# A change to a kernel

A Trainium2 kernel in raw Bass. Each change is traced through the code before it is run; then its result is given, and at the end why.

## The inputs

From the reference program:

~~~python
D_MODEL = 1024
BATCH = 1
SEQ = 1024
DEPTH = 1
DEC_BATCH = 8
DEC_SEQ = 1
PAST_LEN = 8192
PAGE_SIZE = 128
EPS = 1e-6
D_S5 = D_MODEL // 2
S5_GROUP_CH = 16
S5_GROUPS = D_S5 // S5_GROUP_CH
S5_STATE = 64
D_LRU = D_MODEL // 2
LRU_HEADS = 8
LRU_BW = D_LRU // LRU_HEADS
CONV_W = 4
LRU_C = 8.0
PEER_HEADS = 8
PEER_DQ = 256
PEER_DK = PEER_DQ // 2
N_KEYS = 128
N_EXPERTS = N_KEYS * N_KEYS
PEER_TOPK = 16
PEER_BLOCK = 128
D_IN = D_S5 + 2 * D_LRU + 2 * D_MODEL
SPLITS = (D_S5, D_S5 + D_LRU, D_S5 + 2 * D_LRU, D_S5 + 2 * D_LRU + D_MODEL)
kernel_name = "hybrid_s5_rglru_peer_step"
~~~

The reference program's inputs, by name, type and shape:

~~~text
x_prompt: float32 [1, 1024, 1024]
x_sample: float32 [8, 1, 1024]
state_s5_re: float32 [1, 8, 32, 64]
state_s5_im: float32 [1, 8, 32, 64]
state_lru_h: float32 [1, 8, 512]
state_conv: float32 [1, 8, 3, 512]
w_in: float32 [1, 1024, 3584]
s5_lam_re: float32 [1, 32, 64]
s5_lam_im: float32 [1, 32, 64]
s5_log_dt: float32 [1, 32]
s5_b_re: float32 [1, 32, 64, 16]
s5_b_im: float32 [1, 32, 64, 16]
s5_c_re: float32 [1, 32, 16, 64]
s5_c_im: float32 [1, 32, 16, 64]
s5_d: float32 [1, 512]
s5_w_glu: float32 [1, 512, 512]
s5_b_glu: float32 [1, 512]
conv_w: float32 [1, 4, 512]
conv_b: float32 [1, 512]
lru_w_a: float32 [1, 8, 64, 64]
lru_b_a: float32 [1, 8, 64]
lru_w_x: float32 [1, 8, 64, 64]
lru_b_x: float32 [1, 8, 64]
lru_lam: float32 [1, 8, 64]
w_proj_a: float32 [1, 512, 1024]
w_proj_b: float32 [1, 512, 1024]
w_out: float32 [1, 1024, 1024]
norm_mix: float32 [1, 1024]
norm_ffn: float32 [1, 1024]
peer_w_q: float32 [1, 1024, 2048]
peer_keys: float32 [1, 8, 2, 128, 128]
peer_u: float32 [1, 16384, 1024]
peer_v: float32 [1, 16384, 1024]
norm_final: float32 [1024]
~~~

## The kernel

This version passes the check below. Parts that the changes do not touch are left out, as marked.

~~~python
from contextlib import ExitStack
import numpy as np
import concourse.bass as bass
from concourse import mybir
F32 = mybir.dt.float32
U32 = mybir.dt.uint32
I32 = mybir.dt.int32
ALU = mybir.AluOpType
ACT = mybir.ActivationFunctionType
AX = mybir.AxisListType.X
P = 128
D = 1024
KT = D // P
SEQ = 1024
NS = 8
TOK = SEQ + NS
TILES = SEQ // P
C = 256
CH = SEQ // C
N = C + NS
# ... lines 21 to 23 left out
QT = DB // P
SJ = 16
CONV = 4
HEADS = 8
TOPK = 16
NKEY = 128
RING = 4
SLOTS = 28 + 4 + 8 + 8 + 16
NEG = -3.0e38
# ... lines 33 to 42 left out
SLOT = 2 * HEADS * TOPK
UV = 9
# ... lines 45 to 51 left out
U_MIX0, U_OUT0, U_Q0, U_MIX1, U_OUT1, U_Q1, UNITS0 = 36, 44, 52, 56, 64, 72, 88
SLOTS0 = UNITS0 - 4
TRUNK = 28
# ... lines 55 to 192 left out
def build(nc, i_, o_):
    with ExitStack() as ctx:
        ARENA = 56784
        arena = ctx.enter_context(nc.sbuf_tensor("arena", [P, ARENA], F32))
        psum = ctx.enter_context(nc.psum_tensor("psum", [P, 8, 512], F32))
        hn_dram = nc.dram_tensor("hn_scratch", (NS, D), F32, kind="Internal").ap()
        s8_dram = nc.dram_tensor("s8_scratch", (NS, HEADS, 2 * NKEY), F32, kind="Internal").ap()
        def sem(name):
            return ctx.enter_context(nc.semaphore(name))
        T = Arena(arena)
# ... lines 203 to 215 left out
        hT = [hT_all[:, 0:KT * columns(c)].rearrange("p (a b) -> p a b", a=KT) for c in range(CH)]
# ... lines 217 to 220 left out
        uS = T.take(QT, N)
        xl = Arena(arena, gb_at).take(QT, N + CONV - 1)
        xc = T.take(QT, N)
        gy = T.take(QT, N)
# ... lines 225 to 241 left out
        ident = T.take(P)
# ... lines 243 to 266 left out
        S = Arena(arena, s5_at)
# ... lines 268 to 291 left out
        R = Arena(arena, T.at)
        uvring = R.take(UV, 2 * D)
# ... lines 294 to 296 left out
        GLU_AT, MIX_AT, LATER_AT = 6 * D, 8 * D, 16 * D
# ... lines 298 to 303 left out
        idxn = R.take(2 * HEADS, TOPK, dt=U32)
        gn = R.take(2 * HEADS, TOPK)
# ... lines 306 to 318 left out
        sS = xc.rearrange("p a b -> p (a b)")[:, 0:4 * NKEY].rearrange("p (a b) -> p a b", a=4)
        nfs = hT_all[:, 0:D]
        ss = R.take(3)
        iota = R.take(16)
        assert R.at <= ARENA, R.at
        K = Arena(arena, s5_at)
        sM = K.take(4, NKEY)
        oh = K.take(4, 256)
        cd, cd2 = oh[:, 0:2], oh[:, 2:4]
        sv = K.take(4, 16)
        ct, esh, en = K.take(2, 16), K.take(2, 16), K.take(2, 16)
        esum, ersum = K.take(2), K.take(2)
        si = K.take(4, 16, dt=U32)
        pos = K.take(2, 16, dt=U32)
        ab = K.take(2, 2, 16, dt=U32)
        iab = K.take(4, 16)
        sample_of, head_of = K.take(NS), K.take(HEADS)
        spread_i, spread_g = K.take(NS, TOPK), K.take(NS, TOPK)
# ... lines 337 to 350 left out
        tok_in = sem("tok_in")
# ... lines 352 to 359 left out
        unit = sem("unit")
# ... lines 361 to 366 left out
        h_ok = sem("h_ok")
        y_mm = sem("y_mm")
        z_ok = sem("z_ok")
        smp_in, smp_mm = sem("smp_in"), sem("smp_mm")
        a_ok = sem("a_ok")
        glu_mm, glu_ev, a0_ok = sem("glu_mm"), sem("glu_ev"), sem("a0_ok")
        mix_ok = sem("mix_ok")
        x2_ok = sem("x2_ok")
        sq2_ok, ms2_ok, rt2_ok = sem("sq2_ok"), sem("ms2_ok"), sem("rt2_ok")
        hn_ok = sem("hn_ok")
# ... lines 377 to 382 stand in the diff
        st_out = sem("st_out")
        key0_in = sem("key0_in")
        uv_in = [sem(f"uv_in{k}") for k in range(UV)]
        u_used = sem("u_used")
        v_pe = sem("v_pe")
        v_dve = sem("v_dve")
        w_ok, dg_ok = sem("w_ok"), sem("dg_ok")
        second_ok = sem("second_ok")
        fin_in = sem("fin_in")
        sum_ok, add_ok = sem("sum_ok"), sem("add_ok")
# ... lines 393 to 401 left out
        PB = [psum[:, 0, :], psum[:, 1, :]]
        SB = [psum[:, 2, :], psum[:, 3, :]]
        YB = [psum[:, 4, :], psum[:, 5, :]]
        OUTB = [PB, YB, SB]
        MIXB = [SB, YB]
# ... lines 407 to 412 left out
        x2T = PVf
        x2_at = [acc[0], x_tok[:, 0], x_tok[:, 1]]
# ... lines 415 to 418 left out
        def sample_out(part):
            return SB[part // 2][32 * part:32 * part + NS, 256 * (part % 2):256 * (part % 2) + 256]
# ... lines 421 to 428 left out
        def _(sp):
            for half, landed in ((0, x0_in), (1, x_in)):
                cols = slice(KT // 2 * C * half, KT // 2 * C * half + KT // 2 * C)
                sp.dma_start(hT_all[:, cols], i_["xT"][:, cols]).then_inc(landed, 16)
# ... lines 433 to 441 left out
            def slot_free(c, l):
                if home(c, l) is None:
                    at = RINGED[c].index(l) - RING
                    before = c if at >= 0 else c - 1
                    sp.wait_ge(unit, units(before) + slot_unit(before, RINGED[before][at]) + 1)
# ... lines 447 to 456 left out
            def load_x(c, last):
# ... lines 458 to 460 left out
                sp.dma_start(acc[0], i_["x_tok"][c * C:c * C + P, :]).then_inc(tok_in, 16)
                sp.dma_start(x_tok[:, 0], i_["x_tok"][c * C + P:c * C + 2 * P, :]).then_inc(tok_in, 16)
                if last:
                    sp.dma_start(x_tok[0:NS, 1], i_["x_tok"][SEQ:TOK, :]).then_inc(tok_in, 16)
            def next_columns(c):
                at, n = KT * C * (c + 1), KT * columns(c + 1)
                sp.wait_ge(x2_ok, 4 * (c + 1))
# ... lines 468 to 472 left out
            def first_chunk():
                for l in range(RING, SLOTS0):
                    if l == 68:
                        sp.wait_ge(unit, U_MIX1 + KT)
# ... lines 477 to 487 left out
            def chunk(c, last):
                for l in range(SLOTS):
                    if l == 52:
                        if last:
                            sp.wait_ge(x2_ok, 4 * (c + 1) + 2)
# ... lines 493 to 497 left out
                    if l >= 48 and l % 4 == 0:
                        pair = (l - 48) // 4
                        if pair == 0:
                            sp.wait_ge(unit, units(c) + U_OUT)
# ... lines 502 to 528 left out
        def _(pool):
            pool.memset(ident, 0.0).then_inc(cz, 1)
# ... lines 531 to 533 left out
            pool.affine_select(out=ident, in_=ident, compare_op=ALU.not_equal, fill=1.0, base=0,
# ... lines 535 to 538 left out
            for out, pattern, base, mult in ((tau[:, 0:TA], [[2 * TB, TA]], 0, 0), (tau[:, TA:TA + TB], [[2, TB]], 2, 0),
                                             (tau[:, TA + TB:NT], [[1, 1]], 1, 0),
                                             (iota, [[1, 16]], 0, 0), (mk, [[-16, NS]], 0, 1)):
                pool.iota(out, pattern, base=base, channel_multiplier=mult,
                          allow_small_or_imprecise_dtypes=True).then_inc(const_ok, 1)
            def gather(r, column):
                pool.indirect_dma_start(uvring[:, r], None, i_["uv"],
                                        bass.IndirectOffsetOnAxis(column, 0)).then_inc(uv_in[r], 16)
            def gather_to(at, column):
                before = at - UV
                if sample_place(0) <= before < sample_place(HEADS):
                    pool.wait_ge(vs_pe, before - sample_place(0) + 1)
                elif before >= 0:
                    i = before - (HEADS if before >= sample_place(HEADS) else 0)
                    if on_dve(i):
                        pool.wait_ge(v_dve, dve_slots(0, i) + 1)
                    else:
                        pool.wait_ge(v_pe, pe_slots(0, i) + 1)
# ... lines 557 to 566 stand in the diff
                    elif c == 0 and i * 2 * D == LATER_AT:
                        pool.wait_ge(unit, U_OUT1 + 2)
                    gather_to(place(c, i), flat(idxn)[:, i:i + 1])
            for c in range(CH - 1):
                gathers(c, 0, SLOT)
            c = CH - 1
            gathers(c, 0, SA)
            pool.wait_ge(turn_ok, 1)
            for h in range(HEADS):
                gather_to(sample_place(h), iS[:, h:h + 1])
            gathers(c, SA, SLOT)
        @block.scalar
        def _(act):
            def af(out, in_, f, **kw):
                return nc.scalar.activation(out, in_, f, **kw)
            def norm_squares(c, n, half):
                if half == (0 if c else 1):
                    act.wait_ge(x_in, 16 * (c + 1))
                    need(act, hn_ok, 2 * c)
                ks = slice(KT // 2 * half, KT // 2 * half + KT // 2)
                af(ga[:, ks, 0:n], hT[c][:, ks, 0:n], ACT.Square).then_inc(sq_ok, 1)
# ... lines 588 to 590 left out
            def weigh(c, b):
                r = b % DOTS
                act.wait_ge(u_used, SLOT * c + PAIR * (b + 1))
                af(ac[:, r], dots_[:, r], ACT.Gelu_apprx_tanh)
                act.drain()
                for k in range(PAIR):
                    i = PAIR * b + k
                    ins = af(wt[:, r, k:k + 1], ac[:, r, k:k + 1], ACT.Copy, scale=flat(gn)[:, i:i + 1])
                if on_dve(SLOT * c + i):
# ... lines 600 to 602 left out
                for k in range(PAIR):
                    if not on_dve(SLOT * c + PAIR * b + k):
                        ins = af(dg[:, PAIR * (b % 2) + k], ident2, ACT.Copy, scale=wt[:, r, k:k + 1])
                ins.then_inc(dg_ok, 1)
            def weigh_last():
                c, b, i = CH - 1, BC - 1, SLOT - PAIR
                r = b % DOTS
                act.wait_ge(u_used, SLOT * c + i + 1)
                af(ac[:, r, 0:1], dots_[:, r, 0:1], ACT.Gelu_apprx_tanh)
                act.drain()
                af(wt[:, r, 0:1], ac[:, r, 0:1], ACT.Copy, scale=flat(gn)[:, i:i + 1])
# ... lines 614 to 616 left out
                act.wait_ge(u_used, SLOT * c + i + 2)
                af(ac[:, r, 1:2], dots_[:, r, 1:2], ACT.Gelu_apprx_tanh)
                act.drain()
                af(wt[:, r, 1:2], ac[:, r, 1:2], ACT.Copy, scale=flat(gn)[:, i + 1:i + 2]).then_inc(w_ok, 1)
                af(rt2, ones[:, 0:1], ACT.Sqrt)
            def batches(c, lo, hi, prev):
                for s in range(lo, hi):
# ... lines 624 to 632 left out
                    elif stage == 4 and (fc, t) == (CH - 1, 1):
                        rows = o_["y_prompt"][fc * C + t * P:fc * C + t * P + P, :]
                        for half in range(2):
                            cols = slice(512 * half, 512 * half + 512)
                            act.wait_ge(yo_ok, 2 * CH + half)
                            act.dma_start(rows[:, cols], acc[t][:, cols]).then_inc(y_out[t], 16)
# ... lines 639 to 678 left out
            def soft(n, rows, tiles):
                act.wait_ge(cs_ok, n + 1)
                for t in range(tiles):
                    ins = af(en[0:rows, t], esh[0:rows, t], ACT.Exp, accum_out=esum[0:rows, t:t + 1])
                ins.then_inc(exp_ok, 1)
            def square_sum(c, t, rn, junk):
                act.wait_ge(x2_ok, 4 * c + 2 * t + 2)
                af(junk[0:rn], x2_at[t][0:rn], ACT.Square, accum_out=ss[0:rn, t:t + 1])
                act.drain()
            def first_lists(upto):
                def query(u, h, s, dst):
                    act.wait_ge(unit, u + 1)
                    af(dst, PB[s][:, 0:dst.shape[1]], ACT.Copy).then_inc(evac, 1)
                def scores(n, lists_, src):
                    act.wait_ge(s_mm, n + 1)
                    at = 0
                    if n < HEADS:
                        if n == 0:
                            act.wait_ge(root_ok, 1)
                        af(flat(sS[:, 0:2]), src[:, 0:2 * NKEY], ACT.Copy, scale=ss[:, 0:1])
                        at = 2
                    if lists_ > at:
                        af(flat(sS[:, at:lists_]), src[:, at * NKEY:lists_ * NKEY], ACT.Copy)
                    act.drain()
                    act.sem_inc(s_ev, 1)
                def root(n, t):
                    act.wait_ge(ms2_ok, n + 1)
                    af(ss[:, t:t + 1], ss[:, t:t + 1], ACT.Sqrt)
                    act.drain()
                    act.sem_inc(rt2_ok, 1)
                def columns_of(n, t, banks):
                    act.wait_ge(tr_ok, n + 1)
                    af(gb[:, :, P * t:P * t + P], banks.rearrange("p a (k b) -> p (a k) b", b=P), ACT.Copy)
                    act.drain()
                    act.sem_inc(tr_ev, 1)
                def glu(q, n, cols):
                    act.wait_ge(glu_mm, n + 1)
# ... lines 716 to 732 stand in the diff
                        soft(0, P, 1)
                    scores(h, 2, PV[:, h])
                upto(OLD + 3)
                soft(1, P, 1)
                upto(OLD + 4)
                square_sum(0, 1, P, flat(ga)[:, D:2 * D])
                act.sem_inc(sq2_ok, 1)
                root(1, 1)
                upto(OLD + 5)
                columns_of(1, 1, psum[:, 4:6])
                for h in range(2, HEADS):
                    for s in range(2):
# ... lines 745 to 747 left out
                        elif (h, s) == (6, 1):
# ... lines 749 to 766 left out
            def chunk(c, last):
# ... lines 768 to 775 left out
                for q in range(2 if first else 0, QT):
                    upto(at_in(U_U + q) + 1)
                    act.wait_ge(unit, units(c) + U_U + q + 1)
                    ins = af(halves(uS[:, q, 0:C]), parities(PB[q % 2][:, 0:C]), ACT.Copy)
                    if last:
                        ins = af(uS[:, q, C:N], PB[q % 2][:, C:N], ACT.Copy)
# ... lines 782 to 785 left out
                if last:
                    act.drain()
                    for r in range(4):
                        rows = slice(32 * r, 32 * r + 32)
                        af(uDiag[rows, :, NS * r:NS * r + NS], uS[rows, :, C:N], ACT.Copy).then_inc(smp_in, 1)
                act.wait_ge(halo_ok, c + 1)
                af(xl[:, :, 0:CONV - 1], halo, ACT.Copy)
                for q in range(QT):
                    upto(at_in(U_XL + q) + 1)
                    act.wait_ge(unit, units(c) + U_XL + q + 1)
                    af(xl[:, q, CONV - 1:CONV - 1 + n], PB[q % 2][:, 0:n], ACT.Copy).then_inc(evac, 1)
                for q in range(QT):
# ... lines 798 to 800 left out
                    act.wait_ge(unit, units(c) + U_YL + q + 1)
                    af(gy[:, q, 0:n], PB[q % 2][:, 0:n], ACT.Gelu_apprx_tanh).then_inc(evac, 1)
# ... lines 803 to 815 left out
                def mixing_gate(m):
                    u = ga_unit(c, m)
                    act.wait_ge(unit, units(c) + u + 1)
# ... lines 819 to 821 left out
                    af(dst, PB[u % 2][:, 0:n], ACT.Tanh, scale=0.5).then_inc(evac, 1)
                for q in range(QT):
# ... lines 824 to 826 left out
                    for s, dst in ((0, rT), (1, iT)):
                        u = gate_unit(c, q, s)
                        act.wait_ge(unit, units(c) + u + 1)
# ... lines 830 to 861 left out
                for q in range(QT):
                    act.wait_ge(unit, units(c) + U_GLU + q + 1)
                    af(rT[:, q, 0:n], PB[q % 2][:, 0:n], ACT.Tanh, scale=0.5, bias=bglu[:, q:q + 1]).then_inc(evac, 1)
# ... lines 865 to 867 left out
                act.sem_inc(sq2_ok, 1)
# ... lines 869 to 874 left out
                act.sem_inc(rt2_ok, 1)
                upto(AT_TR)
                act.wait_ge(tr_ok, c + 2)
# ... lines 878 to 882 left out
                act.sem_inc(tr_ev, 1)
                for h in range(HEADS):
                    for s in range(2):
# ... lines 886 to 890 left out
                        act.wait_ge(unit, units(c) + U_Q + 2 * h + s + 1)
                        af(qT[:, s, 0:n], PB[s][:, 0:n], ACT.Copy).then_inc(evac, 1)
# ... lines 893 to 903 left out
                    act.sem_inc(s_ev, 1)
# ... lines 905 to 909 left out
                if last:
                    act.wait_ge(s8_out, 16 * HEADS)
                    act.dma_start(flat(sS[0:NS * HEADS, 0:2]), s8_dram.rearrange("t h k -> (t h) k")).then_inc(s8_in, 16)
            act.sem_inc(sum_ok, 1)
# ... lines 914 to 919 left out
            for k in range(KT):
                af(raw[:, k], hT[0][:, k], ACT.Copy, scale=nmix[:, k:k + 1]).then_inc(raw_in, 1)
            norm_root(0, C)
            for q in range(2):
                act.wait_ge(raw_ok, q + 1)
                act.sem_inc(evac, 1)
# ... lines 926 to 941 left out
        def _(dve):
            V = nc.vector
            def tt(out, a, b, op):
                return V.tensor_tensor(out, a, b, op)
            def ts(out, a, s1, s2=None, op0=ALU.mult, op1=ALU.add):
                if s2 is None:
                    return V.tensor_scalar(out, a, s1, None, op0)
                return V.tensor_scalar(out, a, s1, s2, op0, op1)
            def stt(out, a, s1, b, op0=ALU.mult, op1=ALU.add):
                return V.scalar_tensor_tensor(out=out, in0=a, scalar=s1, in1=b, op0=op0, op1=op1)
# ... lines 952 to 955 left out
            def norm_mean(c, n):
                dve.wait_ge(ss_ok, c + 1)
                ts(rstd[:, 0:n], SB[0][:, 0:n], 1.0 / D, EPS).then_inc(ms_ok, 1)
# ... lines 959 to 962 left out
            def norm_scale(c, n, ks):
                for k in ks:
                    stt(hT[c][:, k, 0:n], hT[c][:, k, 0:n], nmix[:, k:k + 1], rstd[:, 0:n], ALU.mult, ALU.mult).then_inc(hT_ok, 1)
# ... lines 966 to 991 left out
            def first_units(q):
                dve.wait_ge(unit, U_U + q + 1)
                tt(halves(uS[:, q, 0:C]), parities(PB[q % 2][:, 0:C]), parities(rstd[:, 0:C]), ALU.mult).then_inc(raw_ok, 1)
# ... lines 995 to 1006 left out
            dve.sem_inc(set_a, 1)
# ... lines 1008 to 1032 left out
            dve.sem_inc(set_a, 1)
# ... lines 1034 to 1091 left out
            dve.sem_inc(bp_ok, 1)
# ... lines 1093 to 1112 left out
            def c_tables():
# ... lines 1114 to 1124 left out
                dve.sem_inc(s5_ok, 1)
# ... lines 1126 to 1145 left out
            def conv(c, q, last):
# ... lines 1147 to 1157 left out
                dve.sem_inc(conv_ok, 1)
            def s5(c, jp):
# ... lines 1160 to 1206 left out
                dve.sem_inc(h_ok, 1)
                yield
            def lru(c, q, last):
# ... lines 1210 to 1230 left out
                dve.sem_inc(lru_ok, 1)
                yield
            def topk(n, rows, tiles, weights, experts):
                K2 = 2 * tiles
                src, M, O = sS[0:rows, 0:K2], sM[0:rows, 0:K2], oh[0:rows, 0:K2]
                SV, SI, IA = sv[0:rows, 0:K2], si[0:rows, 0:K2], iab[0:rows, 0:K2]
                X1, X2, CT, PO = cd[0:rows, 0:tiles], cd2[0:rows, 0:tiles], ct[0:rows, 0:tiles], pos[0:rows, 0:tiles]
                A, EN, RS = ab[0:rows, 0:tiles], en[0:rows, 0:tiles], ersum[0:rows, 0:tiles]
                best, rest = slice(0, 8), slice(8, 16)
                for k in range(K2):
                    V.max(SV[:, k, best], src[:, k])
                dve.drain()
                for k in range(K2):
                    V.match_replace(M[:, k], SV[:, k, best], src[:, k], NEG)
                dve.drain()
                yield
                for k in range(K2):
                    V.max_index(SI[:, k, best], SV[:, k, best], src[:, k])
                for k in range(K2):
                    V.max(SV[:, k, rest], M[:, k])
                dve.drain()
                yield
                for k in range(K2):
                    V.max_index(SI[:, k, rest], SV[:, k, rest], M[:, k])
                S4 = SV.rearrange("p (t s) n -> p t s n", s=2)
                tt(X1.rearrange("p t (a b) -> p t a b", a=16), S4[:, :, 0].unsqueeze(3).to_broadcast([rows, tiles, 16, 16]),
                   S4[:, :, 1].unsqueeze(2).to_broadcast([rows, tiles, 16, 16]), ALU.add)
                dve.drain()
                for t in range(tiles):
                    V.max(CT[:, t, best], X1[:, t])
                dve.drain()
                yield
                for t in range(tiles):
                    V.max_index(PO[:, t, best], CT[:, t, best], X1[:, t])
                    V.match_replace(X2[:, t], CT[:, t, best], X1[:, t], NEG)
                dve.drain()
                for t in range(tiles):
                    V.max(CT[:, t, rest], X2[:, t])
                dve.drain()
                tt(esh[0:rows, 0:tiles], CT, CT[:, :, 0:1].to_broadcast([rows, tiles, 16]), ALU.subtract).then_inc(cs_ok, 1)
                yield
                for t in range(tiles):
                    V.max_index(PO[:, t, rest], CT[:, t, rest], X2[:, t])
                dve.drain()
                ts(A[:, :, 0], PO, 4, None, ALU.logical_shift_right)
                ts(A[:, :, 1], PO, 15, None, ALU.bitwise_and)
                dve.drain()
                O4 = O.rearrange("p k (a b) -> p k a b", a=16)
                tt(O4, A.rearrange("p t s n -> p (t s) n").unsqueeze(3).to_broadcast([rows, K2, 16, 16]),
                   iota[0:rows].unsqueeze(1).unsqueeze(1).to_broadcast([rows, K2, 16, 16]), ALU.is_equal)
                dve.drain()
                yield
                tt(O4, O4, SI.unsqueeze(2).to_broadcast([rows, K2, 16, 16]), ALU.mult)
                dve.drain()
                V.reduce_sum(IA, O4, AX)
                dve.wait_ge(exp_ok, n + 1)
                V.reciprocal(RS, esum[0:rows, 0:tiles])
                dve.drain()
                for t in range(tiles):
                    ts(weights(t), EN[:, t], RS[:, t:t + 1])
# ... lines 1291 to 1296 stand in the diff
                return stt(acc[1], uvring[:, place(c, i) % UV, D:2 * D], wt[:, (BC - 1) % DOTS, PAIR - 1:PAIR], acc[1])
            def add_sums(c, t):
                dve.drain()
                dve.wait_ge(v_pe, pe_slots(c, SLOT // 2 * (t + 1)))
                tt(acc[t][:, 0:512], PV[:, 0], acc[t][:, 0:512], ALU.add)
                for r, o in zip((0, HP), TURNED[1]):
                    v = acc[t][r:r + HP, 512:D]
                    ins = tt(v, PV[o:o + HP, 1], v, ALU.add)
                if (c, t) == (CH - 1, 1):
                    dve.drain()
                    ins = last_row()
                ins.then_inc(add_ok, 1)
            def mean_square(c, t):
                dve.wait_ge(sum_ok, 2 * c + t + 2)
                ts(ss2, ss2, 1.0 / D, EPS).then_inc(fm_ok, 1)
            def scale_y(c, t):
                dve.wait_ge(fr_ok, 2 * c + t + 1)
                V.reciprocal(rt2, rt2)
# ... lines 1315 to 1321 left out
                for cols in [slice(0, D)] if (c, t) != (CH - 1, 1) else [slice(0, 512), slice(512, D)]:
                    stt(acc[t][:, cols], acc[t][:, cols], rt2[:, 0:1], weights[:, cols], ALU.mult, ALU.mult).then_inc(yo_ok, 1)
            def dots(c, b):
                for k in range(PAIR):
# ... lines 1326 to 1328 left out
                    u = uvring[:, at % UV, 0:D]
                    V.tensor_tensor_reduce(out=u, in0=u, in1=hn[i // (SLOT // 2)], scale=1.0, scalar=0.0, op0=ALU.mult,
                                           op1=ALU.add, accum_out=dots_[:, b % DOTS, k:k + 1]).then_inc(u_used, 1)
            def row(c, b):
                i = PAIR * b + PAIR - 1
                if on_dve(SLOT * c + i) and (c, b) != (CH - 1, BC - 1):
                    t = i // (SLOT // 2)
                    dve.drain()
                    dve.wait_ge(w_ok, dve_slots(c, i) + 1)
                    stt(acc[t], uvring[:, place(c, i) % UV, D:2 * D], wt[:, b % DOTS, PAIR - 1:PAIR], acc[t]).then_inc(v_dve, 1)
            def batches(c, lo, hi, prev):
                for s in range(lo, hi):
# ... lines 1341 to 1343 left out
                    elif stage == 2:
                        mean_square(fc, t)
                    elif stage == 3:
# ... lines 1347 to 1353 left out
                    elif s == 0 and prev is not None:
                        row(prev, BC - 1)
                    yield
            def spread_lists():
                rows = slice(0, NS * HEADS)
                blocks = ident[rows, 0:NS * HEADS]
                V.reduce_sum(sample_of[rows], blocks.rearrange("p (t h) -> p t h", h=HEADS), AX)
                V.reduce_sum(head_of[rows], blocks.rearrange("p (t h) -> p h t", h=HEADS), AX)
                dve.drain()
                for dst, src in ((spread_i, i8), (spread_g, g8)):
                    tt(dst[rows], src[rows].unsqueeze(1).to_broadcast([NS * HEADS, NS, TOPK]),
                       sample_of[rows].unsqueeze(2).to_broadcast([NS * HEADS, NS, TOPK]), ALU.mult)
                dve.drain()
                dve.sem_inc(i8_ok, 1)
            def turned_lists():
# ... lines 1369 to 1372 left out
                dve.sem_inc(turn_ok, 1)
            def sample():
                dve.wait_ge(hnS_in, 16 * NS)
                for h in range(HEADS):
                    at = sample_place(h)
                    dve.wait_ge(uv_in[at % UV], 16 * (at // UV + 1))
                    u = uvring[:, at % UV, 0:D]
# ... lines 1380 to 1384 left out
            def sample_mean():
                dve.wait_ge(sums_ok, 1)
                ts(ss[0:NS, 0:1], ss[0:NS, 0:1], 1.0 / D, EPS).then_inc(fms_ok, 1)
            def sample_scale():
                dve.wait_ge(frs_ok, 1)
                V.reciprocal(ss[0:NS, 1:2], ss[0:NS, 1:2])
                dve.drain()
                dve.wait_ge(nfs_in, 16)
                stt(x_tok[0:NS, 1], x_tok[0:NS, 1], ss[0:NS, 1:2], nfs[0:NS], ALU.mult, ALU.mult).then_inc(yos_ok, 1)
            def mix(c, m, u, cols, bank):
                dve.wait_ge(unit, u + 1)
                A, B2 = ga[:, m, cols], gb[:, m, cols]
                n = cols.stop - cols.start
                stt(A, A, 1.0, bank[0][:, 0:n], ALU.add, ALU.mult)
# ... lines 1399 to 1404 stand in the diff
                        v = x2_at[t][0:rn, 256 * part:256 * part + 256]
                        ins = stt(v, sample_out(part), 0.5, v, ALU.mult, ALU.add)
                        if part % 2:
# ... lines 1408 to 1415 stand in the diff
                    ts(ss[:, t:t + 1], ss[:, t:t + 1], 1.0 / D, EPS)
                    dve.drain()
                    dve.sem_inc(ms2_ok, 1)
                def root_inverse(n, t):
                    dve.wait_ge(rt2_ok, n + 1)
                    V.reciprocal(ss[:, t:t + 1], ss[:, t:t + 1])
                    dve.drain()
                    dve.sem_inc(root_ok, 1)
                def scale(n, t):
                    dve.wait_ge(nf_ok, n + 1)
                    stt(hn_at[t], x2_at[t], ss[:, t:t + 1], PBf, ALU.mult, ALU.mult).then_inc(hn_ok, 1)
                def gated(q, n, cols, done):
                    dve.wait_ge(glu_ev, n + 1)
                    stt(uS[:, q, cols], rT[:, q, cols], 1.0, yS[:, q, cols], ALU.add, ALU.mult).then_inc(done, 1)
                early, late = slice(0, P), slice(P, C)
                for q in range(QT):
# ... lines 1432 to 1453 stand in the diff
                dve.wait_ge(s_ev, 2)
                upto(OLD + 1)
                for piece, _ in enumerate(topk(1, P, 1, lambda t: gn[:, 1], lambda t: idxn[:, 1])):
                    if piece == 1:
                        upto(OLD + 2)
                    elif piece == 3:
                        upto(OLD + 3)
                dve.sem_inc(idx_ok, 1)
                upto(OLD + 4)
                dve.wait_ge(unit, U_OUT1 + KT)
                residual(1, P, PB)
                mean(1, 1)
                root_inverse(1, 1)
                scale(1, 1)
                for h in range(2, HEADS + 1):
                    upto(at0_q(h))
                    dve.wait_ge(s_ev, h + 1)
                    if h < HEADS:
                        rounds = topk(h, P, 2, lambda t, h=h: gn[:, HEADS * t + h], lambda t, h=h: idxn[:, HEADS * t + h])
                    else:
                        rounds = topk(h, P, 2, lambda t: gn[:, HEADS + t], lambda t: idxn[:, HEADS + t])
                    for piece, _ in enumerate(rounds):
                        if (h, piece) == (5, 1):
                            norm_mean(1, C)
                        elif (h, piece) == (5, 4):
                            norm_root_inverse(1, C)
                        elif (h, piece) in ((5, 5), (6, 0), (6, 1), (6, 2)):
# ... lines 1481 to 1484 left out
                    dve.sem_inc(idx_ok, 1)
                upto(end(0))
            def chunk(c, last):
# ... lines 1488 to 1519 left out
                for q in range(QT):
                    dve.wait_ge(evac, evacs(c) + U_GLU + q + 1)
                    stt(uS[:, q, 0:n], rT[:, q, 0:n], 1.0, yS[:, q, 0:n], ALU.add, ALU.mult).then_inc(a_ok, 1)
# ... lines 1523 to 1526 left out
                dve.wait_ge(unit, units(c) + U_Q)
                dve.wait_ge(tok_in, 16 * (2 * (c + 1) + (1 if last else 0)))
# ... lines 1529 to 1531 left out
                dve.wait_ge(sq2_ok, c + 2)
# ... lines 1533 to 1535 left out
                dve.sem_inc(ms2_ok, 1)
# ... lines 1537 to 1542 left out
                for t, rn, r0 in rows_of(last):
                    stt(hn_at[t][0:rn], x2_at[t][0:rn], ss[0:rn, t:t + 1], PBf[0:rn], ALU.mult, ALU.mult).then_inc(hn_ok, 1)
                for h in range(HEADS):
# ... lines 1546 to 1558 left out
                    dve.sem_inc(idx_ok, 1)
# ... lines 1560 to 1581 left out
        def _(pe):
            mm = nc.tensor.matmul
# ... lines 1584 to 1589 left out
            def slot(c, l):
                k = home(c, l)
                if k is not None:
                    pe.wait_ge(home_in[k], 16)
                    return homes[k]
                g = ring_at(c, l)
                pe.wait_ge(slot_in[g % RING], 16 * (g // RING + 1))
                return ring[:, g % RING, :]
            def project(c, u, l, rhs, k, n):
# ... lines 1599 to 1608 left out
                ins.then_inc(unit, 1)
# ... lines 1610 to 1671 left out
            def row_everywhere(dst, row, done):
                for k in range(KT):
                    ins = mm(dst[:, P * k:P * k + P], row[:, k:k + 1].to_broadcast([P, P]), ident, start=True, stop=True)
                ins.then_inc(done, 1)
            def final_row(c, s, prev):
# ... lines 1677 to 1679 left out
                elif s == BC + 2:
                    pe.wait_ge(yo_ok, 2 * c + 1)
                    row_everywhere(PBf, nfinT, fin_ok)
                elif s == 2 and prev is not None and c < CH - 1:
                    pe.wait_ge(ms_ok, c + 2)
                    row_everywhere(SBf, nfinT, fin_ok)
            def values(c, b):
# ... lines 1687 to 1689 left out
                for k in range(PAIR):
                    i = PAIR * b + k
                    if not on_dve(SLOT * c + i):
                        last = i - i % (SLOT // 2) + SLOT // 2
                        for half in range(2):
                            at = D + 512 * half
                            for r, o in zip((0, HP), TURNED[half]):
                                ins = mm(PV[o:o + HP, half], dg[r:r + HP, PAIR * (b % 2) + k],
                                         uvring[r:r + HP, place(c, i) % UV, at:at + 512],
                                         start=(i % (SLOT // 2) == 0), stop=(pe_slots(c, i + 1) == pe_slots(c, last)))
                        ins.then_inc(v_pe, 1)
            def batches(c, lo, hi, prev):
                for s in range(lo, hi):
                    if 0 < s <= BC:
                        values(c, s - 1)
                    elif s == 0 and prev is not None:
# ... lines 1706 to 1708 left out
            def turn_lists():
                rows = slice(0, NS * HEADS)
                pe.wait_ge(i8_ok, 1)
                for k, lists_ in enumerate((spread_i, spread_g)):
                    ins = mm(SB[0][:, HEADS * k:HEADS * k + HEADS], lists_[rows].rearrange("p a b -> p (a b)"), head_of[rows],
                             start=True, stop=True)
                ins.then_inc(turn_mm, 1)
            def sample():
                for h in range(HEADS):
                    pe.wait_ge(w8_ok, h + 1)
                    for half in range(2):
                        at = D + 512 * half
                        ins = mm(PS[0:NS, half], w8[:, h], uvring[:, sample_place(h) % UV, at:at + 512],
                                 start=(h == 0), stop=(h == HEADS - 1))
                    ins.then_inc(vs_pe, 1)
            def transposes(t, rn, dst):
# ... lines 1725 to 1738 stand in the diff
                    if t == 2:
                        for part in range(4):
                            ins = mm(sample_out(part), hT[c][:, k, r0:r0 + rn], w[:, 256 * part:256 * part + 256],
                                     start=(k == 0), stop=(k == KT - 1))
                        continue
                    for half in range(2):
                        ins = mm(OUTB[t][half][0:rn], hT[c][:, k, r0:r0 + rn], w[:, 512 * half:512 * half + 512],
                                 start=(k == 0), stop=(k == KT - 1))
                ins.then_inc(unit, 1)
            def first_lists(upto):
                def query(u, s, cols, evicted):
                    w = slot(0, u - 4)
                    pe.wait_ge(evac, evicted)
                    n = cols.stop - cols.start
                    for t in range(KT):
# ... lines 1754 to 1759 stand in the diff
                        ins = mm(GLUB[q][:, 0:P], w[:, P * t:P * t + P], yS[:, t, cols], start=(t == 0), stop=(t == QT - 1))
                    ins.then_inc(glu_mm, 1)
                pe.wait_ge(bu_read, SJ // 2)
# ... lines 1763 to 1790 stand in the diff
                    for s in range(2):
                        ins = mm(PV[:, h, NKEY * s:NKEY * s + NKEY], qT0[:, s], kb0[:, h, s], start=True, stop=True)
                    ins.then_inc(s_mm, 1)
                row_everywhere(PBf, nffnT, nf_ok)
                pe.wait_ge(a_ok, QT)
                for i, m in enumerate(LAST_FIRST):
                    mix(0, TRUNK + QT + m, [b[:, P * (i % 4):P * (i % 4) + P] for b in MIXB[i // 4]], late)
                pe.wait_ge(hn_ok, 1)
                for i, k in enumerate(LAST_FIRST):
                    pe.wait_ge(mix_ok, KT + i + 1)
                    w = slot(0, U_OUT0 - 4 + k)
                    for half in range(2):
                        ins = mm(PB[half], hT[0][:, k, late], w[:, 512 * half:512 * half + 512], start=(i == 0), stop=(i == KT - 1))
                    ins.then_inc(unit, 1)
                    if i % 2 and i > 1:
                        upto(OLD + 1 + i // 2)
                pe.wait_ge(x2_ok, 4)
# ... lines 1808 to 1810 left out
                transposes(1, P, lambda k: psum[:, 4 + k // 4, P * (k % 4):P * (k % 4) + P]).then_inc(tr_ok, 1)
                pe.wait_ge(tr_ev, 2)
                pe.wait_ge(s_ev, 2)
                for h in range(2, HEADS):
                    for s in range(2):
                        upto(at0_proj(h, s))
                        query(U_Q1 + 2 * (h - 2) + s, s, slice(0, C), U_MIX0 + 2 * h + s - 1)
# ... lines 1818 to 1822 left out
                    for t, rn, r0 in rows_of(False):
                        for s in range(2):
                            ins = mm(YB[h % 2][:, NKEY * (2 * t + s):NKEY * (2 * t + s) + NKEY], qT[:, s, r0:r0 + rn],
# ... lines 1826 to 1829 left out
                for h in range(2):
                    for s in range(2):
                        upto(at0_proj(HEADS, 0) + 2 * h + s)
                        query(U_Q1 + 12 + 2 * h + s, s, late, U_MIX0 + 16 + 2 * h + s - 1)
# ... lines 1834 to 1837 left out
                for h in range(2):
                    for s in range(2):
                        ins = mm(YB[0][:, NKEY * (2 * h + s):NKEY * (2 * h + s) + NKEY], qT[:, s, P * h:P * h + P],
# ... lines 1841 to 1843 left out
            def chunk(c, last):
# ... lines 1845 to 1868 left out
                for q in range(QT):
# ... lines 1870 to 1877 left out
                    for s in range(2):
# ... lines 1879 to 1882 left out
                        ins.then_inc(unit, 1)
# ... lines 1884 to 1909 left out
                for m in range(KT):
                    upto(at_mix(m))
                    if m == 0:
                        pe.wait_ge(lru_ok, QT * (c + 1))
                        pe.wait_ge(a_ok, QT * (c + 1))
                    if m >= 2:
                        pe.wait_ge(mix_ok, mixes(c) + m - 1)
                    mix(c, 32 + m, MIXB[m % 2], slice(0, n))
                for k in range(KT):
                    upto(at_out(k))
                    if k == 0:
                        pe.wait_ge(evac, evacs(c) + U_MIX)
                        pe.wait_ge(mix_ok, mixes(c + 1))
# ... lines 1923 to 1925 left out
                pe.wait_ge(x2_ok, 4 * c + 2)
# ... lines 1927 to 1932 left out
                ins.then_inc(tr_ok, 1)
# ... lines 1934 to 1964 left out
def kernel(**inputs):
# ... lines 1966 to 1995 left out
    ins = {
        "xT": x_columns, "x_tok": x, "w_in": w_in, "w_glu": tiles(a["s5_w_glu"][0]),
        "w_ab": np.concatenate([tiles(a["w_proj_a"][0]), tiles(a["w_proj_b"][0])], axis=2),
        "w_out": a["w_out"][0].reshape(KT, P, D),
        "lam_re": states(a["s5_lam_re"][0]), "lam_im": states(a["s5_lam_im"][0]),
        "log_dt": a["s5_log_dt"][0].reshape(SJ, 2).T,
# ... lines 2002 to 2012 left out
    ins = {f"in_{k}": np.ascontiguousarray(v) for k, v in ins.items()}
# ... lines 2014 to 2017 left out
    o_ = {k: nc.dram_tensor(f"out_{k}", s, F32, kind="ExternalOutput").ap() for k, s in outs.items()}
# ... lines 2019 to 2030 left out
~~~

## The check

Each version is built for the chip and then run in the instruction-level simulator with its race detector on. The run must end, and the outputs must be finite and agree with the reference within bounds. A version can fail by a data race, a semaphore race, a deadlock, NaN or inf, wrong values, a read of memory that it has not written, or a refusal by the build. The simulator fills memory that was never written with NaN and refuses most reads of bytes that still belong to an earlier tile. The race detector takes semaphore waits and drains, with what follows from them, as order. Queue order serves between TensorE's matmuls and transposes, except in the row-tile case below; on another engine it does not order a compute instruction's write after an earlier compute instruction's read, whatever the distance. It also counts as data races, when nothing orders them, two engines on one PSUM bank and 32-partition quadrant, reads included; two matmuls from different row tiles of one tiling mode into one bank and quadrant; and two Pool instructions in which different Q7 cores both read or both write the same 16 partitions, the cores being counted from each operand's start partition. A wait on an engine's compute instruction covers its earlier compute instructions. Most reads of SBUF or PSUM bytes last written under another tensor's name are refused, padding included.

## Change 1, to the kernel above

~~~diff
--- before.py
+++ after.py
@@ -377,6 +377,8 @@
         hns_out = sem("hns_out")
         tr_ok, tr_ev = sem("tr_ok"), sem("tr_ev")
         cols_ok, root_ok = sem("cols_ok"), sem("root_ok")
+        half_mm, tr0_ok = sem("half_mm"), sem("tr0_ok")
+        best_ok = sem("best_ok")
         s_mm, s_ev = sem("s_mm"), sem("s_ev")
         cs_ok, exp_ok = sem("cs_ok"), sem("exp_ok")
         idx_ok = sem("idx_ok")
@@ -557,10 +559,16 @@
                 gather(at % UV, column)
             def gathers(c, first, last):
                 for i in range(first, last):
-                    if i < SLOT // 2 and i % TOPK == 0:
+                    if (c, i) == (0, 0):
+                        pool.wait_ge(best_ok, 1)
+                    elif (c, i) == (0, TOPK // 2):
+                        pool.wait_ge(idx_ok, 1)
+                    elif i < SLOT // 2 and i % TOPK == 0:
                         pool.wait_ge(idx_ok, lists(c) + i // TOPK + 1)
                     if c == 0 and i == SLOT // 2:
                         pool.wait_ge(idx_ok, lists(1))
+                    if c == 0 and i * 2 * D == GLU_AT:
+                        pool.wait_ge(glu_mm, 2 * QT)
                     if c == 0 and MIX_AT <= i * 2 * D < LATER_AT:
                         m = 2 * i - MIX_AT // D
                         pool.wait_ge(unit, U_MIX1 + LAST_FIRST.index(m + 1) + 1)
@@ -716,17 +724,20 @@
                     af(rT[:, q, cols], GLUB[q][:, 0:P], ACT.Tanh, scale=0.5, bias=bglu[:, q:q + 1]).then_inc(glu_ev, 1)
                 for q in range(QT):
                     glu(q, q, slice(0, P))
-                square_sum(0, 0, P, uvring[:, 0, 0:D])
-                act.sem_inc(sq2_ok, 1)
-                act.wait_ge(tr_ok, 1)
+                act.wait_ge(tr0_ok, 1)
                 for k in range(KT // 2):
                     af(gb[:, k, 0:P], x2T[:, P * k:P * k + P], ACT.Copy, scale=nffnT[:, k:k + 1])
                 act.drain()
                 act.sem_inc(tr_ev, 1)
-                for q in range(QT):
+                square_sum(0, 0, P, uvring[:, 0, 0:D])
+                act.sem_inc(sq2_ok, 1)
+                for q in range(2):
                     glu(q, QT + q, slice(P, C))
                 root(0, 0)
                 for h in range(2):
+                    if h:
+                        for q in range(2, QT):
+                            glu(q, QT + q, slice(P, C))
                     for s in range(2):
                         query(U_Q0 + 2 * h + s, h, s, qT0[:, s])
                     if h:
@@ -1291,6 +1302,74 @@
                     stt(experts(t), IA[:, 2 * t], float(NKEY), IA[:, 2 * t + 1])
                 dve.drain()
                 yield
+            def first_topk():
+                src, M, O, SV, SI, IA = sS[:, 0:2], sM[:, 0:2], oh[:, 0:2], sv[:, 0:2], si[:, 0:2], iab[:, 0:2]
+                X1, X2, CT, PO, A = cd[:, 0], cd2[:, 0], ct[:, 0], pos[:, 0], ab[:, 0]
+                best, rest = slice(0, 8), slice(8, 16)
+                O4 = O.rearrange("p k (a b) -> p k a b", a=16)
+                def digits(part):
+                    ts(A[:, 0, part], PO[:, part], 4, None, ALU.logical_shift_right)
+                    ts(A[:, 1, part], PO[:, part], 15, None, ALU.bitwise_and)
+                def picks(part):
+                    tt(O4[:, :, part], A[:, :, part].unsqueeze(3).to_broadcast([P, 2, 8, 16]),
+                       iota.unsqueeze(1).unsqueeze(1).to_broadcast([P, 2, 8, 16]), ALU.is_equal)
+                def names(part):
+                    tt(O4[:, :, part], O4[:, :, part], SI.unsqueeze(2).to_broadcast([P, 2, 8, 16]), ALU.mult)
+                def sums(part):
+                    V.reduce_sum(IA[:, :, part], O4[:, :, part], AX)
+                def rows(part):
+                    stt(idxn[:, 0, part], IA[:, 0, part], float(NKEY), IA[:, 1, part])
+                for k in range(2):
+                    V.max(SV[:, k, best], src[:, k])
+                dve.drain()
+                for k in range(2):
+                    V.match_replace(M[:, k], SV[:, k, best], src[:, k], NEG)
+                dve.drain()
+                for k in range(2):
+                    V.max(SV[:, k, rest], M[:, k])
+                for k in range(2):
+                    V.max_index(SI[:, k, best], SV[:, k, best], src[:, k])
+                dve.drain()
+                tt(X1.rearrange("p (a b) -> p a b", a=16), SV[:, 0].unsqueeze(2).to_broadcast([P, 16, 16]),
+                   SV[:, 1].unsqueeze(1).to_broadcast([P, 16, 16]), ALU.add)
+                for k in range(2):
+                    V.max_index(SI[:, k, rest], SV[:, k, rest], M[:, k])
+                dve.drain()
+                V.max(CT[:, best], X1)
+                dve.drain()
+                V.max_index(PO[:, best], CT[:, best], X1)
+                dve.drain()
+                digits(best)
+                V.match_replace(X2, CT[:, best], X1, NEG)
+                dve.drain()
+                picks(best)
+                dve.drain()
+                names(best)
+                dve.drain()
+                sums(best)
+                V.max(CT[:, rest], X2)
+                dve.drain()
+                rows(best)
+                tt(esh[:, 0], CT, CT[:, 0:1].to_broadcast([P, 16]), ALU.subtract).then_inc(cs_ok, 1)
+                dve.drain()
+                dve.sem_inc(best_ok, 1)
+                V.max_index(PO[:, rest], CT[:, rest], X2)
+                dve.drain()
+                digits(rest)
+                dve.drain()
+                picks(rest)
+                dve.drain()
+                names(rest)
+                dve.drain()
+                sums(rest)
+                dve.drain()
+                rows(rest)
+                dve.wait_ge(exp_ok, 1)
+                V.reciprocal(ersum[:, 0:1], esum[:, 0:1])
+                dve.drain()
+                ts(gn[:, 0], en[:, 0], ersum[:, 0:1])
+                dve.drain()
+                dve.sem_inc(idx_ok, 1)
             def last_row():
                 c, i = CH - 1, SLOT - 1
                 dve.wait_ge(w_ok, dve_slots(c, i) + 1)
@@ -1399,6 +1478,9 @@
                 stt(B2, B2, 1.0, bank[1][:, 0:n], ALU.add, ALU.mult)
                 dve.drain()
                 stt(hT[c][:, m, cols], A, 0.5, B2, ALU.mult, ALU.add).then_inc(mix_ok, 1)
+            def residual_half(t, rn, banks, half):
+                v = x2_at[t][0:rn, 512 * half:512 * half + 512]
+                stt(v, banks[half][0:rn], 0.5, v, ALU.mult, ALU.add).then_inc(x2_ok, 1)
             def residual(t, rn, banks):
                 if t == 2:
                     for part in range(4):
@@ -1408,8 +1490,7 @@
                             ins.then_inc(x2_ok, 1)
                     return
                 for half in range(2):
-                    v = x2_at[t][0:rn, 512 * half:512 * half + 512]
-                    stt(v, banks[half][0:rn], 0.5, v, ALU.mult, ALU.add).then_inc(x2_ok, 1)
+                    residual_half(t, rn, banks, half)
             def first_lists(upto):
                 def mean(n, t):
                     dve.wait_ge(sq2_ok, n + 1)
@@ -1432,22 +1513,24 @@
                     gated(q, q, early, a0_ok)
                 for m in range(KT):
                     mix(0, m, U_MIX0 + m, early, MIXB[m % 2])
+                dve.wait_ge(tok_in, 32)
+                dve.wait_ge(half_mm, 1)
+                residual_half(0, P, OUTB[0], 0)
                 dve.wait_ge(unit, U_OUT0 + KT)
-                dve.wait_ge(tok_in, 32)
-                residual(0, P, OUTB[0])
-                mean(0, 0)
+                residual_half(0, P, OUTB[0], 1)
                 dve.wait_ge(tr_ok, 1)
                 for k in range(KT // 2, KT):
                     ts(gb[:, k, 0:P], x2T[:, P * k:P * k + P], nffnT[:, k:k + 1])
                 dve.drain()
                 dve.sem_inc(cols_ok, 1)
-                for q in range(QT):
+                mean(0, 0)
+                for q in range(2):
                     gated(q, QT + q, late, a_ok)
                 root_inverse(0, 0)
                 dve.wait_ge(s_ev, 1)
-                for _ in topk(0, P, 1, lambda t: gn[:, 0], lambda t: idxn[:, 0]):
-                    pass
-                dve.sem_inc(idx_ok, 1)
+                first_topk()
+                for q in range(2, QT):
+                    gated(q, QT + q, late, a_ok)
                 scale(0, 0)
                 for i, m in enumerate(LAST_FIRST):
                     mix(0, m, U_MIX1 + 4 * (i // 4) + 3, late, [b[:, P * (i % 4):P * (i % 4) + P] for b in MIXB[i // 4]])
@@ -1725,14 +1808,16 @@
                 for k in range(KT):
                     ins = nc.tensor.transpose(dst(k), hn_at[t][0:rn, P * k:P * k + P], ident[0:rn, 0:rn])
                 return ins
+            def mix_side(w, side, banks, cols):
+                src = (uS, gy)[side]
+                for t in range(QT):
+                    ins = mm(banks[side][:, 0:cols.stop - cols.start], w[:, 512 * side + P * t:512 * side + P * t + P],
+                             src[:, t, cols], start=(t == 0), stop=(t == QT - 1))
+                return ins
             def mix(c, l, banks, cols):
                 w = slot(c, l)
-                n = cols.stop - cols.start
-                for side, src in ((1, gy), (0, uS)):
-                    for t in range(QT):
-                        ins = mm(banks[side][:, 0:n], w[:, 512 * side + P * t:512 * side + P * t + P],
-                                 src[:, t, cols], start=(t == 0), stop=(t == QT - 1))
-                ins.then_inc(unit, 1)
+                mix_side(w, 1, banks, cols)
+                mix_side(w, 0, banks, cols).then_inc(unit, 1)
             def out(c, l, k, rows):
                 w = slot(c, l)
                 for t, rn, r0 in rows:
@@ -1754,6 +1839,8 @@
                         ins = mm(PB[s][:, 0:n], w[:, P * t:P * t + P], gb[:, t, cols], start=(t == 0), stop=(t == KT - 1))
                     ins.then_inc(unit, 1)
                 early, late = slice(0, P), slice(P, C)
+                def transpose(k):
+                    return nc.tensor.transpose(x2T[:, P * k:P * k + P], x2_at[0][:, P * k:P * k + P], ident)
                 def glu(q, cols):
                     w = slot(0, TRUNK + q)
                     for t in range(QT):
@@ -1763,28 +1850,43 @@
                 for q in range(QT):
                     glu(q, early)
                 pe.wait_ge(lru_ok, QT)
-                for m in range(KT):
-                    if m < 2:
-                        pe.wait_ge(a0_ok, QT)
-                    else:
-                        pe.wait_ge(mix_ok, m - 1)
+                pe.wait_ge(glu_ev, QT)
+                w01 = [slot(0, TRUNK + QT + m) for m in range(2)]
+                for m in range(2):
+                    mix_side(w01[m], 1, MIXB[m], early)
+                pe.wait_ge(a0_ok, QT)
+                for m in range(2):
+                    mix_side(w01[m], 0, MIXB[m], early).then_inc(unit, 1)
+                for m in range(2, KT):
+                    pe.wait_ge(mix_ok, m - 1)
                     mix(0, TRUNK + QT + m, MIXB[m % 2], early)
                 pe.wait_ge(evac, U_MIX0)
-                pe.wait_ge(mix_ok, KT)
-                for k in range(KT):
-                    out(0, U_OUT0 - 4 + k, k, [(0, P, 0)])
+                for half in range(2):
+                    for k in range(KT):
+                        w = slot(0, U_OUT0 - 4 + k)
+                        pe.wait_ge(mix_ok, k + 1)
+                        ins = mm(PB[half], hT[0][:, k, early], w[:, 512 * half:512 * half + 512], start=(k == 0), stop=(k == KT - 1))
+                        if half:
+                            ins.then_inc(unit, 1)
+                    if half == 0:
+                        ins.then_inc(half_mm, 1)
+                pe.wait_ge(x2_ok, 1)
+                for k in range(KT // 2):
+                    ins = transpose(k)
+                ins.then_inc(tr0_ok, 1)
                 glu(0, late)
+                pe.wait_ge(x2_ok, 2)
+                for k in range(KT // 2, KT):
+                    ins = transpose(k)
+                ins.then_inc(tr_ok, 1)
                 glu(1, late)
-                pe.wait_ge(x2_ok, 2)
-                for k in range(KT):
-                    ins = nc.tensor.transpose(x2T[:, P * k:P * k + P], x2_at[0][:, P * k:P * k + P], ident)
-                ins.then_inc(tr_ok, 1)
-                glu(2, late)
-                glu(3, late)
                 pe.wait_ge(tr_ev, 1)
                 pe.wait_ge(cols_ok, 1)
                 pe.wait_ge(key0_in, 16)
                 for h in range(2):
+                    if h:
+                        glu(2, late)
+                        glu(3, late)
                     for s in range(2):
                         query(U_Q0 + 2 * h + s, s, early, U_MIX0 + 2 * h)
                     pe.wait_ge(evac, U_MIX0 + 2 * h + 2)
~~~

### Trace

1. The diff in order:
 - Semaphores `half_mm`, `tr0_ok`, `best_ok`.
 - Pool `gathers`: slots 0..7 wait `best_ok`, slot 8 waits `idx_ok` 1, and `i*2*D == GLU_AT` gains a `glu_mm` wait.
 - ACT: the `gb` copies move before `square_sum`, keyed on `tr0_ok`; late `glu` splits into q 0,1 and q 2,3.
 - DVE: `first_topk` replaces `topk(0, ...)`, touching `sS, sM, oh, sv, si, iab, ct, pos, ab, idxn, gn`.
 - DVE: `residual_half`, with `x2_ok` per half; `mean` and the late `gated` calls move.
 - PE: `mix_side`; gy sides of mixes 0,1 run before `a0_ok`; the out projection is half-major; transposes come in two halves; glu 2,3 move into h=1.

2. Pool. Slot 3 has 3*2*D = 6*D = GLU_AT, so slots 0,1,2 go after `best_ok`, and slot 3 also waits `glu_mm` 8 (four early plus four late). That increment sits on the last matmul of `glu(3, late)`, so w_glu has been read. Slots 4..7 keep the `U_MIX1` waits. Slot 8 waits `idx_ok` 1, then `U_OUT1 + 2`. Slot 16 waits `idx_ok` for the second list.
 Does the ACT junk in `uvring[:, 0, 0:D]` collide with gather 0? `square_sum` drains, then `sq2_ok`, DVE `mean`, and much later `best_ok`. Ordered.
 Do slots 0..2 hold something the h=1 queries or late glu still read? The printed homes start at 6*D; the earlier layout lines are left out, and nothing printed reads there.

3. PE early mix. `mix_side(w01[m], 1, ...)` writes `MIXB[0][1]` (bank 3) and `MIXB[1][1]` (bank 5) before `a0_ok`. gy is covered by `lru_ok` QT. Could ACT still be reading GLUB there? `GLUB`'s definition is left out, but `pe.wait_ge(glu_ev, QT)` means ACT has finished all four reads. The uS sides go to banks 2 and 4 after `a0_ok`. Each side has its own bank, so the interleaved groups do not clear each other's written bits. `unit` still rises once per m, 37 for m=0 and 38 for m=1; m=2 waits `mix_ok` 1 before reusing banks 2 and 3.

4. Out projection. Half 0 runs k=0..7 into bank 0, waiting `mix_ok` 1..8; half 1 runs into bank 1 and increments `unit` eight times, 45 to 52. `U_OUT0 + KT` = 52 agrees.
 Would half-major order starve a weight ring of four, as no unit rises during half 0? The same loads `U_OUT0 - 4 + k` are taken again in the late pass, after all eight early uses. So all eight must be resident together already, and queries 48..51 are used between the two passes. A ring of 4 could not have served that, so these are homes. Closed.
 DVE reads bank 0 after `half_mm` 1 while PE writes bank 1: different banks. Reading bank 1 waits `unit` 52.
 Moving `tok_in` 32 earlier delays DVE only; PE needs no residual to finish half 1, so no cycle.

5. Transposes. Four blocks fill 512 columns, so k 0..3 land in the first bank of x2T and k 4..7 in the second. ACT reads the first after `tr0_ok` while PE later writes the second; DVE reads the second after `tr_ok` 1. The first half reads `acc[0]` columns 0..511 after `x2_ok` 1 while DVE writes 512..1023: disjoint. Scores for h=0 overwrite PV only after `tr_ev` 1 and `cols_ok` 1. ACT's `gb` writes at k<4 follow `x2_ok` 1, which covers DVE's earlier mixes of those columns.
 `tr_ok` reaches 1 here and 2 at the later `transposes(1, ...)`, as `columns_of(1, 1, ...)` expects. `square_sum` still waits `x2_ok` 2.

6. Late glu. q=0 is issued between the transposes and q=1 after them; q=2,3 precede the h=1 queries. Could GLUB clash with PB or PV? The passing order issued glu 0,1 with DVE reading PB unsynchronised, and glu 2,3 immediately before queries into PB, with ACT's reads not ordered before them. It also ran transposes into PV beside ACT's glu reads. GLUB in those banks would have raced, so GLUB is among banks 2..5. Those are free once `mix_ok` 8 is met in the half-0 loop, and the late mix waits `a_ok` QT.

7. Wait cycle. PE at `tr_ev`/`cols_ok`: ACT needs `tr0_ok`, DVE needs `tr_ok`, both issued. ACT then does `square_sum`, glu counts 5 and 6, and `root` on `ms2_ok` 1 from DVE `mean`, which waits `sq2_ok` 1. DVE reaches `gated` on `glu_ev` 5 and 6, then `root_inverse`. Scores(0) gives `s_ev` 1. DVE goes to `cs_ok` 1 and later waits `exp_ok` 1. ACT at h=1 waits `glu_mm` 7 and 8, the queries, then `soft(0)`; PE supplies these after `evac` 38. None waits for DVE past `cs_ok`. Then `glu_ev` 8 feeds `gated` 2,3. No cycle.

8. `first_topk` memory. X1 is `oh[:, 0]`, X2 is `oh[:, 2]`, O is `oh[:, 0:2]`, so `picks(best)` overwrites X1. X1's last readers are `max_index(PO best)` and `match_replace(X2)`, both before a drain preceding `picks`. X2 lies outside O, so the second max and index remain valid. `names(best)` needs all 16 SI columns; the rest columns were written before the drain ahead of `V.max(CT best)`. `rows(best)` follows `sums` and a drain; a further drain precedes `best_ok`, and the gather of columns 0..7 does not touch the columns that `rows(rest)` writes.
 Does ACT's `scores(1)` overwrite `sS[:, 0:2]` while it is read? The last src reader is `max_index(SI best)`, well before `cs_ok`; `soft(0)` waits `cs_ok` before `scores(1)`. Closed.
 Shapes: O4[:, :, part] is [P,2,8,16] and IA[:, :, part] is [P,2,8]; the arithmetic matches `topk`. Final drains precede `idx_ok`.

9. Could `first_topk` or the sS write destroy rT or yS, still needed for q=2,3? sS lies on xc, which the lru uses beside the rT gates. K starts at s5_at; where rT and yS are taken is left out. Nothing printed puts them under K. An early/late column split keeps uS writes disjoint.

10. Forecast: no fault found. The riskiest new access is the early gather into uvring with w_glu still in use, closed by `pool.wait_ge(glu_mm, 2 * QT)`; the next is the PB half read, closed by `half_mm`. The remaining doubt is in the hidden layouts.

Verdict before the run: it passes the check (chance of passing: 80 in 100).

### Result

The version passed the check. It also gave the right result on a Trainium2 chip.

## Why change 1 passed

A near version failed with a data race:

~~~text
RaceCondition: Single-core race (core 0)
WRITE(arena) without proper synchronization with prior op READ(arena) which is PE instruction #641, but this WRITE is only synchronized with PE instructions through #640. The current op is SDMA packets on SWDGE queue 0 (qPoolDynamic) engines 0,1,2,3,4,5,6,7,8,9,10,11,12,13,14,15 (#3 on engine 0).
Prior Instruction I-17543 :  PE Matmult wait:S[home_in10]>=16 out=[dt.float32@psum_set+2048:[[4096, 128], [1, 128]]] in=[dt.float32@arena_set+19912:[[56784, 128], [1, 128]], dt.float32@arena_set+35313:[[56784, 128], [1, 128]]] start_tensor_calc=True stop_tensor_calc=False tile_size=(128, 128) tile_position=(0, 0) 
[cut]
~~~

From that version to this one:

~~~diff
--- before.py
+++ after.py
@@ -568,4 +568,6 @@
                     if c == 0 and i == SLOT // 2:
                         pool.wait_ge(idx_ok, lists(1))
+                    if c == 0 and i * 2 * D == GLU_AT:
+                        pool.wait_ge(glu_mm, 2 * QT)
                     if c == 0 and MIX_AT <= i * 2 * D < LATER_AT:
                         m = 2 * i - MIX_AT // D
~~~

The riskiest place is the early gather. `best_ok` releases slots 0 to 7, and slot 3 starts at 3 × 2·D = `GLU_AT`; up to `MIX_AT` it is the whole w_glu.

The change also moves `glu(2, late)` and `glu(3, late)` after the h=0 scores. The latest PE work that `best_ok` covers is those scores: DVE waits for `s_ev` 1, which ACT raises after `s_mm` 1.

The near version's message fits exactly: the Pool-queue DMA write was ordered through PE #640 only. The unordered read, #641, is a matmul with start true and stop false that carries a home wait, likely the first matmul of `glu(2, late)`. The message does not name the slot; slot 3 follows from the constants.

`pool.wait_ge(glu_mm, 2 * QT)` closes this. Four early and four late increments make 8, and the eighth is on the last matmul of `glu(3, late)`. The rule, that a wait on an engine's compute instruction covers its earlier compute instructions, is stated with the check; the Trainium skill adds that matmuls complete in program order.

In the kernel before the change, all late glu matmuls preceded the h=0 scores, so `idx_ok` 1 covered them. In the new version `idx_ok` 1 still does, through `exp_ok`, because `soft(0, P, 1)` follows ACT's waits on `glu_mm` 7 and 8. Only slot 3, released by `best_ok`, needed more.

The trace in hindsight. The forecast was right. Step 2 decided it: it placed slot 3 at `GLU_AT`, counted `glu_mm` to 8 and tied it to `glu(3, late)`; step 10 named that access as riskiest, and the near version broke there.

One sentence of step 6 is false: in the passing order ACT read the late glu results only after its wait on `tr_ok` 1, so the transposes did not run beside those reads. GLUB in PV is excluded all the same, because the transposes would have overwritten glu 0 and 1 before ACT read them, and glu 2 and 3, issued right after the transposes, would have raced there with the reads of `x2T`.

Step 6 inferred GLUB's banks from old ordering; the message's output offset of 2048 in a 4096-element row is bank 4, within its range of 2 to 5. Step 4 inferred that the out weights are homes. Steps 2 and 9 rested on left-out layout lines for slots 0 to 2 and for `rT` and `yS` under `K`; the pass settles these for the checker, and the chip run gave the right result.

To carry over. When a gather into reused weight space is released earlier, or the last readers of those weights are moved later, check slot by slot that its wait chain still reaches the last matmul reading the bytes it overwrites.
